# A change to a kernel

A Trainium2 kernel in raw Bass for eight cores. Each change is traced through the code before it is run; then its result is given, and at the end why.

## The inputs

From the reference program:

~~~python
D_MODEL = 1024
BATCH = 1
SEQ = 16384
DEPTH = 1
DEC_BATCH = 128
DEC_SEQ = 8
PAST_LEN = 16384
N_HEADS = 16
N_KV_HEADS = 4
HEAD_DIM = D_MODEL // N_HEADS
GROUP = N_HEADS // N_KV_HEADS
ATTN_WIDTH = N_HEADS * HEAD_DIM
KV_WIDTH = N_KV_HEADS * HEAD_DIM
WINDOW = 128
BLOCK = 128
ROPE_THETA = 10000.0
CONV_WIDTH = D_MODEL
CONV_K = 3
N_META = 16
EPS = 1e-6
NEG_INF = -1e30
IN_SIZES = (ATTN_WIDTH, KV_WIDTH, KV_WIDTH, ATTN_WIDTH,
            CONV_WIDTH, CONV_WIDTH, CONV_WIDTH, CONV_WIDTH, D_MODEL, D_MODEL)
IN_WIDTH = sum(IN_SIZES)
def setup_inputs(seed: int = 0) -> dict:
    key = jax.random.key(seed)
    ks = jax.random.split(key, 16)
    f32 = jnp.float32
    nrm = lambda k, shape, scale=1.0: jax.random.normal(k, shape, f32) * scale
    return {
        'x_prompt': nrm(ks[0], (BATCH, SEQ, D_MODEL)),
        'x_sample': nrm(ks[1], (DEC_BATCH, DEC_SEQ, D_MODEL)),
        'cache_k': nrm(ks[2], (DEPTH, DEC_BATCH, WINDOW, N_KV_HEADS, HEAD_DIM)),
        'cache_v': nrm(ks[3], (DEPTH, DEC_BATCH, WINDOW, N_KV_HEADS, HEAD_DIM)),
        'state_conv': nrm(ks[4], (DEPTH, DEC_BATCH, CONV_K - 1, CONV_WIDTH)),
        'meta_tokens': nrm(ks[5], (N_META, D_MODEL)),
        'norm_w': 1.0 + nrm(ks[6], (DEPTH, D_MODEL), 0.02),
        'w_in': nrm(ks[7], (DEPTH, D_MODEL, IN_WIDTH), D_MODEL ** -0.5),
        'q_norm_w': 1.0 + nrm(ks[8], (DEPTH, HEAD_DIM), 0.02),
        'k_norm_w': 1.0 + nrm(ks[9], (DEPTH, HEAD_DIM), 0.02),
        'sinks': nrm(ks[10], (DEPTH, N_HEADS)),
        'conv_w': nrm(ks[11], (DEPTH, CONV_K, CONV_WIDTH), CONV_K ** -0.5),
        'w_proj_a': nrm(ks[12], (DEPTH, ATTN_WIDTH, D_MODEL), ATTN_WIDTH ** -0.5),
        'w_proj_b': nrm(ks[13], (DEPTH, CONV_WIDTH, D_MODEL), CONV_WIDTH ** -0.5),
        'w_out': nrm(ks[14], (DEPTH, D_MODEL, D_MODEL), D_MODEL ** -0.5),
    }
~~~

## The kernel

This version passes the check below. Parts that the changes do not touch are left out, as marked.

~~~python
import contextlib
import itertools
import numpy as np
import concourse.bass as bass
import concourse.mybir as mybir
from concourse.bass_utils import run_bass_kernel_spmd
F32 = mybir.dt.float32
BF16 = mybir.dt.bfloat16
AF = mybir.ActivationFunctionType
ALU = mybir.AluOpType
AX = mybir.AxisListType
D = 1024
NCORES = 8
NSEQ = 16
EPS = 1e-6
PAST_LEN = 16384
N_META = 16
IN_W = 8704
OFF = {"q": 0, "k": 1024, "v": 1280, "za": 1536, "b": 2560, "c": 3584, "h": 4608,
       "zb": 5632, "ga": 6656, "gb": 7680}
SAMPLE, HALO, NU = 16, 17, 18
TOK = NU * 128
XU = [SAMPLE, HALO] + list(range(16))
NX = len(XU)
QU = [SAMPLE] + list(range(16))
QITEMS = [("kv", u) for u in XU] + [("q0", u) for u in QU] + [("q1", u) for u in QU]
NQ = len(QITEMS)
QLAG = 3
NQB = 4
Q_WEIGHT = {"kv": 1.0, "q0": 2.0, "q1": 2.0}
TILES = [(2048, 128, 130)] + [(t * 512, 512, 512) for t in range(4)]
NB = 8 * len(TILES)
MITEMS = [(j, 1) for j in range(8)] + [(j, t) for j in range(8) for t in range(2, 5)]
NM = len(MITEMS)
CONV_END, M_RATE = 11, 1.6
PRE_J, Q_J = 2, 7
ITEMS = [(0, 0), (0, 1), (1, 0), (1, 1)] + [(j, t) for t in range(2, 5) for j in range(PRE_J)]
ITEMS += [(j, t) for j in range(PRE_J, 8) for t in range(5)]
ITEM = {jt: k for k, jt in enumerate(ITEMS)}
K_PRE, K_Q = PRE_J * 5, Q_J * 5
KINDS = ("c", "h", "zb", "b")
STEPS = [(u, gp) for u in [SAMPLE] + list(range(16)) for gp in range(2)]
NS = len(STEPS)
NF = 2 + 32
LEAD = 3
RING = 8
FA_SHARE = 11
Q_SMALL = 0.6
Q_FULL_TILES = (4 + Q_SMALL) * (Q_J - PRE_J) - 2.2
def fill_of(i):
    f = i + LEAD
    return f if 0 <= f < NF else None
def make_plan():
    plan = []
    due = []
    def add(*ev):
        plan.append(ev)
        for d in list(due):
            d[0] -= 1
            if d[0] <= 0:
                due.remove(d)
                plan.append(d[1])
    def conv(k, e):
        add("B", k, e)
        if k < NB and ITEMS[k][1] == 4 and 4 * ITEMS[k][0] + e not in (26, 27):
            due.append([2, ("W", 4 * ITEMS[k][0] + e + RING)])
    def steps():
        for k in range(NB + (K_Q == NB)):
            for e in range(4 if k < NB else 3):
                yield k, e
    todo = steps()
    plan += [("W", 0), ("W", 1)]
    after = {(0, e): 2 + e for e in range(4)}
    for t in range(2, 5):
        k = ITEM[1, t - 1]
        for n, ke in enumerate(((k - 1, 2), (k - 1, 3), (k, 0), (k, 1))):
            after[ke] = 2 + 4 * (t - 1) + n
    add("X", 0)
    plan += [("W", 2), ("W", 3)]
    add("X", 1)
    for k, e in itertools.islice(todo, 4 * K_PRE):
        conv(k, e)
        if (k, e) in after:
            x = after[k, e]
            add("X", x)
            if x == 3:
                plan += [("W", ch) for ch in range(4, RING)]
            if x in (10, 14):
                add("L", "wq%d" % (x // 4 - 2))
    add("L", "masks")
    t, load, full = 0, 0.0, 0
    weight = [Q_WEIGHT[q[0]] for q in QITEMS] + [1.0] * QLAG
    total = sum(weight)
# ... lines 94 to 108 left out
    def merge():
        for m, (j, t) in enumerate(MITEMS):
            for e in range(4):
                yield "M", m, e
            if m < 8:
                yield "M4", j
    def merged(ev):
        add(*ev)
        if ev[0] == "M4":
            for e in range(4):
                due.append([1 + e, ("W", 32 + 4 * ev[1] + e + RING)])
        elif ev[1] >= 8 and MITEMS[ev[1]][1] == 4 and MITEMS[ev[1]][0] < 6:
            due.append([2, ("W", 64 + 4 * MITEMS[ev[1]][0] + ev[2] + RING)])
    todo_m = merge()
    conv_w = sum(1.0 if ITEMS[k][1] else 0.25 for k in range(K_Q, NB) for _ in range(4))
    conv_rate = conv_w / (CONV_END + LEAD + 1)
    room = 0.0
    for i in range(-LEAD, NS + 3):
        room += conv_rate if i <= CONV_END else M_RATE
        slot = []
# ... lines 129 to 142 left out
        for n, ev in enumerate(slot):
# ... lines 144 to 146 left out
                conv(*ev[1:])
            else:
                merged(ev)
        if len(slot) < 2:
            add("PV", i - 1)
        if i == 5:
            plan.extend([("W", 34), ("W", 35)])
        if i == CONV_END:
            for ke in todo:
                conv(*ke)
    for ev in todo_m:
        if ev[0] == "M" and ev[2] == 0 and ("ALONE",) not in plan:
            plan.append(("ALONE",))
# ... lines 160 to 166 left out
def build_program():
    nc = bass.Bass("TRN2", target_bir_lowering=False)
    def din(name, shape):
        return nc.dram_tensor(name, shape, F32, kind="ExternalInput").ap()
    def dout(name, shape):
        return nc.dram_tensor(name, shape, F32, kind="ExternalOutput").ap()
# ... lines 173 to 200 left out
    BASE = 16512
    R1 = 145600
    R2 = R1 + 13696
    def sb(name, off, shape, dt=F32):
        return nc.alloc_sbuf_tensor_at("s_" + name, shape, dt, offset=BASE + off)
    plan = make_plan()
    M_ALONE = next(ev[1] for ev in plan[plan.index(("ALONE",)):] if ev[0] == "M")
    shared = [ev for ev in plan[:plan.index(("ALONE",))] if ev[0] in ("M", "M4")]
    with contextlib.ExitStack() as st:
        def sem(name):
            return st.enter_context(nc.semaphore("s_" + name))
        pair = [st.enter_context(nc.psum_tensor("p_pair%d" % i, [128, 2, 512], F32)) for i in range(4)]
        def bank(i):
            return pair[i // 2][:, i % 2, :]
        def bank_bf(i, n):
            return bank(i).bitcast(BF16)[:, 0:n * 128].rearrange("p (a b) -> p a b", b=128)
        def conv_bank(k, e):
            return (6, 7, 0, 1)[e] if k < K_Q else (6, 5, 6, 5)[e]
        def merge_bank(*ev):
            if ev in shared:
                return bank((6, 5)[shared.index(ev) % 2])
            return bank(2 * ev[2] + ev[1] % 2)
        XT_BANK, Q_BANK = (4, 5), (2, 3, 4, 5)
        SC, PVO, ZA_BANK = pair[0], pair[1], (4, 7)
        xnT = sb("xnT", 0, [128, 8, TOK], BF16)
# ... lines 226 to 240 left out
        mhalf = sb("mhalf", 110016, [128, 1])
        cpo = sb("cpo", 109856, [128, 8, 2])
        convh = sb("convh", 109920, [128, 8, 3])
        KT = sb("KT", 110592, [128, NU, 2, 128], BF16)
        V65 = sb("V65", 119808, [128, NU, 4, 65], BF16)
        ring = [sb("ring%d" % i, 129216 + 2048 * i, [128, 8, 128], BF16) for i in range(RING)]
        xbuf = [sb("xbuf%d" % i, 80384 + 4096 * i, [128, D]) for i in range(4)]
        xnb = [sb("xnb%d" % i, 96768 + 2048 * i, [128, D], BF16) for i in range(2)]
        nwb = sb("nwb", 100864, [128, D])
        cbuf = sb("cbuf", R1, [128, 520])
        ybuf = sb("ybuf", R1 + 2080, [128, 512])
        gbuf = sb("gbuf", R1 + 4128, [128, 512])
        ubuf = [sb("ubuf%d" % i, R1 + 6176 + 2080 * i, [128, 514]) for i in range(3)]
        us = [sb("us%d" % i, R1 + 12416 + 640 * i, [128, 16, 10]) for i in range(2)]
        cso = stT
        wqkv = [sb("wqkv%d" % i, R2 + 8192 * i, [128, 8, 512], BF16) for i in range(2)]
        rot = sb("rot", R2 + 16384, [128, NU, 2, 64])
        QO = R2 + 25600
# ... lines 259 to 263 left out
        vf = sb("vf", QO + 23552, [128, 256])
        tabk = sb("tabk", 96768, [128, NU, 2, 64])
        wza = [sb("wza%d" % i, R2 + 2048 * i, [128, 8, 128], BF16) for i in range(8)]
        ckT = sb("ckT", R2 + 16384, [128, 2, NSEQ, 128], BF16)
        V65c = sb("V65c", R2 + 24576, [128, NSEQ, 4, 65], BF16)
        za = [sb("za%d" % i, R2 + (32896, 16384)[i], [128, 8, 256]) for i in range(2)]
        za_s = sb("za_s", 129216 + 2 * 2048, [128, 8, 128])
        PT = [sb("PT%d" % i, R2 + 41088 + 4096 * i, [128, 2, 2, 512], BF16) for i in range(2)]
        th = sb("th", R2 + 49280, [128, 512])
        oT = [sb("oT%d" % i, R2 + (16384, 24576)[i // 2] + 1024 * (i % 2), [128, 4, 128], BF16) for i in range(4)]
        onb = [sb("onb%d" % i, R2 + 51328 + 1024 * i, [128, 4, 128], BF16) for i in range(2)]
        mix_s = sb("mix_s", R1 + 8192, [128, 8, 128], BF16)
        mix_0 = sb("mix_0", R1, [128, 8, 512], BF16)
# ... lines 277 to 281 left out
        xo = [sb("xo%d" % i, 110592 + 4096 * i, [128, D]) for i in range(4)]
        xo += [sb("xo%d" % (i + 4), 4096 * i, [128, D]) for i in range(9)]
        NXO = len(xo)
        d_nw, d_cw, d_const, d_rot, d_id, d_copy = sem("nw_full"), sem("convw_full"), sem("const_full"), sem("rot_full"), sem("id_full"), sem("copied")
        d_x = [sem("x%d_full" % i) for i in range(4)]
        d_wq = [sem("wqkv%d_full" % i) for i in range(3)]
        d_ring = [sem("ring%d_full" % i) for i in range(RING)]
        d_ck, d_mask, d_wza, d_wo = sem("cache_full"), sem("masks_full"), sem("wza_full"), sem("wo_full")
        d_kv = {15: sem("kv15_stored"), SAMPLE: sem("kv16_stored")}
        d_conv = sem("conv_stored")
        d_xo = [sem("xo%d_full" % i) for i in range(NXO)]
        d_y = [sem("y%d_stored" % i) for i in range(NXO)]
        s_xsq, s_xln, s_xrt, s_xn, s_xtr, s_xev = (sem("x_squared"), sem("x_mean"), sem("x_rinv"), sem("x_normed"),
# ... lines 295 to 301 left out
        s_cev, s_u, s_y0, s_y1, s_y2, s_y3 = (sem("c_evicted"), sem("u_done"), sem("tap2"), sem("tap1"), sem("tap0"),
                                              sem("conv_b"))
        s_usin, s_car, s_e1, s_e2, s_sz, s_g, s_ob = (sem("state_in"), sem("carried"), sem("zb_exp"), sem("zb_log"),
                                                      sem("zb_sig"), sem("zb_gate"), sem("ob_done"))
        s_cpo, s_cso, s_half = sem("conv_p_out"), sem("conv_s_out"), sem("half_taps")
# ... lines 307 to 314 left out
        def ucol(u):
            return slice(u * 128, (u + 1) * 128)
        def heads(ap, n):
            return ap[:, 0:n * 64].rearrange("p (h d) -> p h d", d=64)
        def halves(ap):
            return ap.rearrange("p (h t d) -> p h t d", t=2, d=32)
        def products(n):
            return tCS[n % 2][:, :, 0:n_heads(n) * 64]
        def n_heads(n):
            return 4 if QITEMS[n][0] == "kv" else 8
        def next_u(k):
            j, t = ITEMS[k]
            return ubuf[ITEM[j, t + 1] % 3]
        def n_carry(k):
            j, t = ITEMS[k]
            return len([i for i in range(ITEM[j, t - 1] + 1) if ITEMS[i][1] in (1, 2, 3)])
        def wait_turned(e, n):
            for i in range(n, max(n - NQB, -1), -1):
                e.wait_ge(d_qT[i % NQB], 16 * (i // NQB + 1))
        def consumed(*ev):
            if ev[0] == "M4":
                return s_ps, ev[1] + 1
            return (s_sa, s_m1, s_sb, s_m2)[ev[2]], ev[1] + 1
        def mix_of(u):
            if u == SAMPLE:
                return mix_s[:]
            return mix_0[:, :, ucol(u)] if u < 4 else mix_1[:, :, ucol(u - 4)]
        def turned(n):
            return oT[n if n < 2 else 2 + n % 2]
        def sync_program(e):
            def load_x(i):
                if i >= 4:
                    e.wait_ge(s_xn, i - 3)
                e.dma_start(out=xbuf[i % 4][:], in_=xin[XU[i] * 128:(XU[i] + 1) * 128, :]).then_inc(d_x[i % 4], 16)
            load_x(0)
            e.dma_start(out=nwb[:], in_=norm_w.unsqueeze(0).broadcast_to([128, D])).then_inc(d_nw, 16)
            load_x(1)
            e.dma_start(out=convw[:], in_=conv_w).then_inc(d_cw, 16)
# ... lines 353 to 356 left out
            for dst, src in ((wqk[:, 0, :], qnw.unsqueeze(0).broadcast_to([128, 64])),
                             (wqk[:, 1, :], knw.unsqueeze(0).broadcast_to([128, 64])),
                             (esink[:], sinks.unsqueeze(0).broadcast_to([128, 16])),
                             (esink_s[:], sinks_s)):
                e.dma_start(out=dst, in_=src).then_inc(d_const, 16)
            for ev in plan:
                if ev[0] == "Q" and NX <= ev[1] < NX + 2 * NSEQ:
# ... lines 364 to 384 left out
            def load_xo(i):
                e.dma_start(out=xo[i % NXO][:], in_=xin[QU[i] * 128:(QU[i] + 1) * 128, :]).then_inc(d_xo[i % NXO], 16)
# ... lines 387 to 406 left out
        def tensor_program(e):
            e.wait_ge(d_id, 16)
            for ev in plan:
                if ev[0] == "X":
                    i = ev[1]
                    e.wait_ge(s_xn, i + 1)
                    if i >= 2:
                        e.wait_ge(s_xev, i - 1)
                    tp = bank_bf(XT_BANK[i % 2], 8)
                    for k in range(8):
                        ins = e.transpose(out=tp[:, k, :], in_=xnb[i % 2][:, k * 128:(k + 1) * 128], identity=ident[:])
                    ins.then_inc(s_xtr, 1)
                elif ev[0] == "B" and ev[1] < NB:
                    _, k, ty = ev
                    j, t = ITEMS[k]
                    c0, w, wh = TILES[t]
                    ch = 4 * j + ty
                    if t == 0:
                        e.wait_ge(d_ring[ch % RING], 16 * (ch // RING + 1))
                    if ty == 0 and k < K_PRE:
                        e.wait_ge(s_xev, 2 + 4 * t)
                    if k == K_Q and ty == 1:
                        e.wait_ge(s_rp, NQ)
                        e.wait_ge(s_ssum, NQ)
                    elif k > K_Q and ty < 2:
                        e.wait_ge((s_g, s_y3)[ty], k)
                    elif k >= K_Q and ty >= 2:
                        e.wait_ge((s_cev, s_u)[ty - 2], k + 1)
                    elif k > 0:
                        e.wait_ge((s_cev, s_u, s_g, s_y3)[ty], k)
                    width = wh if ty < 2 else w
                    o = bank(conv_bank(k, ty))[:, 0:width]
                    for kk in range(8):
                        ins = e.matmul(o, lhsT=ring[ch % RING][:, kk, :], rhs=xnT[:, kk, c0:c0 + width],
                                       start=(kk == 0), stop=(kk == 7))
                    ins.then_inc(s_b[ty], 1)
                elif ev[0] == "Q":
                    t = ev[1]
                    if t < NQ:
                        kind, u = QITEMS[t]
# ... lines 447 to 455 left out
                        for k in range(8):
                            ins = e.matmul(bank(Q_BANK[t % 4]), lhsT=xnT[:, k, ucol(u)], rhs=wqkv[w % 2][:, k, :],
                                           start=(k == 0), stop=(k == 7))
                        ins.then_inc(s_qmm, 1)
                elif ev[0] in ("S0", "S1") and 0 <= ev[1] < NS:
                    i, kb = ev[1], int(ev[0][1])
# ... lines 462 to 503 left out
                elif ev[0] == "PV" and 0 <= ev[1] < NS:
# ... lines 505 to 524 left out
                    else:
                        for g2 in range(2):
                            for c in range(4):
                                for kb in range(2):
                                    ku = u if kb == 1 else (HALO if u == 0 else u - 1)
                                    ins = e.matmul(PVO[:, g2, c * 65:(c + 1) * 65],
                                                   lhsT=pk[kb][:, g2, c * 128:(c + 1) * 128],
                                                   rhs=V65[:, ku, 2 * gp + g2, :], start=(kb == 0), stop=(kb == 1))
                    ins.then_inc(s_pv, 1)
                elif ev[0] == "M4":
                    j = ev[1]
                    g = shared.index(ev)
                    e.wait_ge(*consumed(*shared[g - 2]))
                    for n, src in enumerate((xnT, xnT, qT, obT)):
                        ty = (0, 2, 1, 3)[n]
                        for k in range(8):
                            ins = e.matmul(merge_bank(*ev)[:, n * 128:(n + 1) * 128],
                                           lhsT=ring[(4 * j + ty) % RING][:, k, :], rhs=src[:, k, 2048:2176],
                                           start=(k == 0), stop=(k == 7))
                    ins.then_inc(s_ms, 1)
                elif ev[0] == "M" and ev[1] < NM:
                    _, m, ty = ev
                    j, t = MITEMS[m]
                    c0 = TILES[t][0]
                    ch = (32 if m < 8 else 64) + 4 * j + ty
                    if t < 3:
                        e.wait_ge(d_ring[ch % RING], 16 * (ch // RING + 1))
                    if ty == 1:
                        e.wait_ge(s_gate, 2 + 8 * t)
                    elif ty == 3:
                        e.wait_ge(s_ob, ITEM[7, t] + 1)
                    if ev in shared:
                        g = shared.index(ev)
                        if g >= 2:
                            e.wait_ge(*consumed(*shared[g - 2]))
                        else:
                            e.wait_ge((s_g, s_y3)[g], NB)
                    elif m < M_ALONE + 2:
                        if ty == 0:
# ... lines 564 to 573 left out
                        e.wait_ge(s_m1, m - 1)
                    elif ty == 2:
                        e.wait_ge(s_sb, m - 1)
                    else:
                        e.wait_ge(s_m2, m - 1)
                    for k in range(8):
                        ins = e.matmul(merge_bank(*ev), lhsT=ring[ch % RING][:, k, :],
                                       rhs=(xnT, qT, xnT, obT)[ty][:, k, c0:c0 + 512], start=(k == 0), stop=(k == 7))
                    ins.then_inc((s_ga, s_pa, s_gb, s_pb)[ty], 1)
            e.wait_ge(d_wo, 32)
            e.wait_ge(s_mixs, 8)
            for i in range(17):
                u = QU[i]
                if i >= 5:
                    e.wait_ge(s_mix, NM - 3 + u // 4)
                for h in range(2):
# ... lines 590 to 594 left out
                    for k in range(8):
                        ins = e.matmul(bank(n % 8), lhsT=mix_of(u)[:, k, :], rhs=wo[:, k, h * 512:(h + 1) * 512],
                                       start=(k == 0), stop=(k == 7))
                    ins.then_inc(s_o, 1)
        def scalar_program(e):
            def square_x(i):
                e.wait_ge(d_x[i % 4], 16 * (i // 4 + 1))
                if i >= 2:
                    e.wait_ge(s_xtr, i - 1)
                    e.wait_ge(s_xn, i - 1)
                    e.wait_ge(s_xrt, i - 1)
                e.activation(out=xnb[i % 2][:], in_=xbuf[i % 4][:], func=AF.Square, scale=1.0 / 32,
                             accum_out=ssx[i % 2][:]).then_inc(s_xsq, 1)
# ... lines 608 to 610 left out
            for ev in plan:
                if ev[0] == "X":
                    i = ev[1]
                    e.wait_ge(s_xtr, i + 1)
                    e.copy(out=xnT[:, :, ucol(XU[i])], in_=bank_bf(XT_BANK[i % 2], 8)).then_inc(s_xev, 1)
                    if i == 1:
                        square_x(2)
                    if 1 <= i < NX - 2:
                        square_x(i + 2)
                elif ev[0] == "B" and ev[1] < NB and ev[2] == 0:
# ... lines 621 to 623 left out
                    if t == 0:
                        if k == 0:
                            e.wait_ge(d_cw, 32)
                        elif j >= 2:
                            e.wait_ge(s_y2, ITEM[j - 2, 0] + 1)
                        e.copy(out=us[j % 2][:, :, 0:2], in_=stT[:, 16 * j:16 * j + 16, :]).then_inc(s_usin, 1)
                    if k > 0:
                        e.wait_ge(s_u, k)
                    e.wait_ge(s_b[0], k + 1)
                    e.copy(out=cbuf[:, 0:wh], in_=bank(conv_bank(k, 0))[:, 0:wh]).then_inc(s_cev, 1)
                elif ev[0] == "B" and ev[1] < NB and ev[2] == 2:
                    k = ev[1]
                    j, t = ITEMS[k]
                    w = TILES[t][1]
                    cw = convw if k < K_Q else convh
                    if k > 0:
                        e.wait_ge(s_ob, k)
                        if ITEMS[k - 1][1] in (1, 2, 3):
                            e.wait_ge(s_y2, k)
                            e.copy(out=next_u(k - 1)[:, 0:2], in_=ubuf[(k - 1) % 3][:, 512:514]).then_inc(s_car, 1)
                    z = bank(conv_bank(k, 2))[:, 0:w]
                    if k < K_PRE:
                        e.wait_ge(s_b[2], k + 1)
                        e.activation(out=gbuf[:, 0:w], in_=z, func=AF.Silu).then_inc(s_g, 1)
                    e.wait_ge(s_u, k + 1)
                    if k == K_Q:
                        e.wait_ge(s_half, 1)
                    if t == 0:
                        e.activation(out=ybuf[:, 0:128].rearrange("p (s t) -> p s t", t=8), in_=us[j % 2][:, :, 2:10],
                                     func=AF.Copy, scale=cw[:, j, 2:3]).then_inc(s_y0, 1)
                    else:
                        e.activation(out=ybuf[:], in_=ubuf[k % 3][:, 2:514], func=AF.Copy,
                                     scale=cw[:, j, 2:3]).then_inc(s_y0, 1)
                    if K_PRE <= k < K_Q:
                        e.wait_ge(s_b[2], k + 1)
                        e.activation(out=gbuf[:, 0:w], in_=z, func=AF.Exp, scale=-1.0).then_inc(s_e1, 1)
                        e.wait_ge(s_e1, k - K_PRE + 1)
                        e.activation(out=gbuf[:, 0:w], in_=gbuf[:, 0:w], func=AF.Ln, bias=1.0).then_inc(s_e2, 1)
                        e.wait_ge(s_e2, k - K_PRE + 1)
                        e.activation(out=gbuf[:, 0:w], in_=gbuf[:, 0:w], func=AF.Exp, scale=-1.0).then_inc(s_sz, 1)
                    elif k >= K_Q:
                        e.wait_ge(s_b[2], k + 1)
                        e.activation(out=gbuf[:, 0:w], in_=z, func=AF.Tanh, scale=0.5).then_inc(s_sz, 1)
                    if t == 0:
                        e.wait_ge(s_usin, j + 1)
                        e.copy(out=cso[:, 16 * j:16 * j + 16, :], in_=us[j % 2][:, :, 8:10]).then_inc(s_cso, 1)
                    elif t == 4:
                        e.copy(out=cpo[:, j, :], in_=ubuf[k % 3][:, 512:514]).then_inc(s_cpo, 1)
                elif ev[0] == "Q":
                    t = ev[1]
                    if t == 0:
                        e.preload_act_table_set("natural_log_exp_and_others")
                    if t < NQ:
                        n = t
# ... lines 678 to 681 left out
                        if n >= 2:
                            e.wait_ge(s_ssum, n - 1)
                        e.activation(out=sq[n % 2][:, 0:w], in_=acc[:, 0:w], func=AF.Square).then_inc(s_sq, 1)
                        if kind == "kv":
                            if n == 0:
                                e.wait_ge(s_ones, 1)
                            if u in (15, SAMPLE):
                                if u == 15:
                                    e.wait_ge(d_kv[SAMPLE], 32 * NSEQ)
                                e.copy(out=vf[:], in_=acc[:, 256:512]).then_inc(s_vf, 1)
                            e.copy(out=V65[:, u, :, 0:64],
                                   in_=acc[:, 256:512].rearrange("p (g d) -> p g d", d=64)).then_inc(s_v, 1)
# ... lines 694 to 724 left out
                elif ev[0] == "FB" and fill_of(ev[1]) is not None:
                    f = fill_of(ev[1])
                    e.wait_ge(s_za, f + 1)
                    if f >= 1:
                        e.wait_ge(s_zg, f)
                    e.activation(out=th[:], in_=bank(ZA_BANK[f % 2]), func=AF.Tanh, scale=0.5).then_inc(s_th, 1)
                elif ev[0] == "M4":
                    j = ev[1]
# ... lines 733 to 735 left out
                    e.activation(out=sgs[:].rearrange("p a b -> p (a b)"), in_=merge_bank(*ev)[:, 0:256],
                                 func=AF.Tanh, scale=0.5).then_inc(s_ss, 1)
                elif ev[0] == "M" and ev[1] < NM and ev[2] in (0, 2):
                    _, m, ty = ev
                    if m == 0:
                        e.wait_ge(s_ob, NB)
                    if m >= 2:
                        e.wait_ge(s_mix, m - 1)
                    if ty == 0:
                        e.wait_ge(s_ga, m + 1)
                        e.activation(out=sga[m % 2][:], in_=merge_bank(*ev), func=AF.Tanh, scale=0.5).then_inc(s_sa, 1)
                    else:
                        e.wait_ge(s_gb, m + 1)
                        e.activation(out=sgb[m % 2][:], in_=merge_bank(*ev), func=AF.Tanh, scale=0.5).then_inc(s_sb, 1)
        def vector_program(e):
            def norm_x(i):
                e.wait_ge(s_xrt, i + 1)
                e.scalar_tensor_tensor(out=xnb[i % 2][:], in0=xbuf[i % 4][:], scalar=rsx[i % 2][:, 0:1], in1=nwb[:],
                                       op0=ALU.mult, op1=ALU.mult).then_inc(s_xn, 1)
            def taps_of(k):
                j, t = ITEMS[k]
                if t == 0:
                    return ([us[j % 2][:, :, i:i + 8] for i in range(2)],
                            ybuf[:, 0:128].rearrange("p (s t) -> p s t", t=8))
                return [ubuf[k % 3][:, i:i + 512] for i in range(2)], ybuf[:]
            def mask_scores(i):
                u, _ = STEPS[i]
                p = PT[i % 2]
                e.wait_ge(s_exp, 2 * i + 2)
                if u == SAMPLE:
                    v = p[:, 0, :, :].rearrange("p g (a t) -> p (g a) t", t=8)
                    e.tensor_tensor(out=v, in0=v, in1=cmask[:].unsqueeze(1).broadcast_to([128, 128, 8]), op=ALU.mult)
                    mk = masks[:, 3, :].rearrange("p (s t) -> p s t", t=8).unsqueeze(2).broadcast_to([128, 16, 4, 8])
                    for g2 in range(2):
                        v = p[:, 1, g2, :].rearrange("p (s c t) -> p s c t", c=4, t=8)
                        ins = e.tensor_tensor(out=v, in0=v, in1=mk, op=ALU.mult)
                else:
                    mk = masks[:, 1:3, :][:, ::-1, :] if u == 0 else masks[:, 0:2, :]
                    v = p[:].rearrange("p k g (a t) -> p k (g a) t", t=128)
                    ins = e.tensor_tensor(out=v, in0=v, in1=mk.unsqueeze(2).broadcast_to([128, 2, 8, 128]), op=ALU.mult)
                ins.then_inc(s_msk, 1)
            def taps_w(k):
                return convw if k < K_Q else convh
            def first_tap(k):
                j, t = ITEMS[k]
                tap, yv = taps_of(k)
                e.wait_ge(s_y0, k + 1)
                if t == 0:
                    e.wait_ge(s_usin, j + 1)
                elif t >= 2:
                    e.wait_ge(s_car, n_carry(k))
                e.scalar_tensor_tensor(out=yv, in0=tap[1], scalar=taps_w(k)[:, j, 1:2], in1=yv, op0=ALU.mult,
                                       op1=ALU.add).then_inc(s_y1, 1)
            def last_tap(k):
                tap, yv = taps_of(k)
                e.wait_ge(s_y1, k + 1)
                e.scalar_tensor_tensor(out=yv, in0=tap[0], scalar=taps_w(k)[:, ITEMS[k][0], 0:1], in1=yv,
                                       op0=ALU.mult, op1=ALU.add).then_inc(s_y2, 1)
            def gate_zb(k):
                w = TILES[ITEMS[k][1]][1]
                z = bank(conv_bank(k, 2))[:, 0:w]
                e.wait_ge(s_sz, k - K_PRE + 1)
                if k < K_Q:
                    e.tensor_tensor(out=gbuf[:, 0:w], in0=gbuf[:, 0:w], in1=z, op=ALU.mult).then_inc(s_g, 1)
                else:
                    e.scalar_tensor_tensor(out=gbuf[:, 0:w], in0=gbuf[:, 0:w], scalar=1.0, in1=z, op0=ALU.add,
                                           op1=ALU.mult).then_inc(s_g, 1)
            def times_b(k):
                w = TILES[ITEMS[k][1]][1]
                e.wait_ge(s_b[3], k + 1)
                e.wait_ge(s_y2, k + 1)
                e.tensor_tensor(out=ybuf[:, 0:w], in0=ybuf[:, 0:w], in1=bank(conv_bank(k, 3))[:, 0:w],
                                op=ALU.mult).then_inc(s_y3, 1)
            def gate_conv(k):
                j, t = ITEMS[k]
                c0, w, _ = TILES[t]
                e.wait_ge(s_y3, k + 1)
                e.wait_ge(s_g, k + 1)
                if k == K_PRE:
                    e.wait_ge(s_xtr, NX)
                elif k == ITEM[5, 0]:
                    e.wait_ge(s_rp, NX)
                e.tensor_tensor(out=obT[:, j, c0:c0 + w], in0=ybuf[:, 0:w], in1=gbuf[:, 0:w], op=ALU.mult).then_inc(s_ob, 1)
            def make_u(k):
                j, t = ITEMS[k]
                hp = bank(conv_bank(k, 1))
                e.wait_ge(s_cev, k + 1)
                e.wait_ge(s_b[1], k + 1)
                if k >= 3:
                    e.wait_ge(s_y2, k - 2)
                if t == 0:
                    if k == 0:
                        e.wait_ge(d_cw, 32)
                        e.tensor_scalar(out=convh[:], in0=convw[:], scalar1=0.5, scalar2=None,
                                        op0=ALU.mult).then_inc(s_half, 1)
                    e.tensor_tensor(out=us[j % 2][:, :, 2:10], in0=cbuf[:, 0:128].rearrange("p (s t) -> p s t", t=8),
                                    in1=hp[:, 0:128].rearrange("p (s t) -> p s t", t=8), op=ALU.mult)
                    if k >= 2:
                        e.wait_ge(s_y2, k - 1)
                    e.tensor_tensor(out=next_u(k)[:, 0:2], in0=cbuf[:, 128:130], in1=hp[:, 128:130],
                                    op=ALU.mult).then_inc(s_u, 1)
                else:
                    e.tensor_tensor(out=ubuf[k % 3][:, 2:514], in0=cbuf[:, 0:512], in1=hp, op=ALU.mult).then_inc(s_u, 1)
            def gate_attention(n):
                u, gp = STEPS[n]
                e.wait_ge(d_oT[n % 2], 16 * (n // 2 + 1))
                if u == SAMPLE:
                    e.wait_ge(s_zg, 2)
                    e.tensor_tensor(
                        out=qT[:, 4 * gp:4 * gp + 4, 2048:2176].rearrange("p c (s t) -> p c s t", t=8),
                        in0=turned(n)[:].rearrange("p a b -> p (a b)").rearrange("p (s c t) -> p c s t", c=4, t=8),
                        in1=za_s[:, 4 * gp:4 * gp + 4, :].rearrange("p c (s t) -> p c s t", t=8),
                        op=ALU.mult).then_inc(s_gate, 1)
                else:
                    half = u // 2
                    e.wait_ge(s_zg, 2 + 4 * half + 4)
                    zc = (u % 2) * 128
                    e.tensor_tensor(out=qT[:, 4 * gp:4 * gp + 4, ucol(u)], in0=turned(n)[:],
                                    in1=za[half % 2][:, 4 * gp:4 * gp + 4, zc:zc + 128], op=ALU.mult).then_inc(s_gate, 1)
            def gate_tile(f):
                e.wait_ge(s_th, f + 1)
# ... lines 857 to 866 left out
                e.scalar_tensor_tensor(out=dst, in0=th[:], scalar=1.0, in1=bank(ZA_BANK[f % 2]), op0=ALU.add,
                                       op1=ALU.mult).then_inc(s_zg, 1)
            def gate_a(m):
                e.wait_ge(s_sa, m + 1)
                e.wait_ge(s_pa, m + 1)
                e.scalar_tensor_tensor(out=sga[m % 2][:], in0=sga[m % 2][:], scalar=1.0, in1=merge_bank("M", m, 1),
                                       op0=ALU.add, op1=ALU.mult).then_inc(s_m1, 1)
            def gate_b(m):
                e.wait_ge(s_sb, m + 1)
                e.wait_ge(s_pb, m + 1)
                e.scalar_tensor_tensor(out=sgb[m % 2][:], in0=sgb[m % 2][:], scalar=1.0, in1=merge_bank("M", m, 3),
                                       op0=ALU.add, op1=ALU.mult).then_inc(s_m2, 1)
            def mix(m):
                j, t = MITEMS[m]
                dst = mix_0[:, j, :] if t == 1 else mix_1[:, j, (t - 2) * 512:(t - 1) * 512]
                e.wait_ge(s_m1, m + 1)
                e.wait_ge(s_m2, m + 1)
                e.tensor_tensor(out=dst, in0=sga[m % 2][:], in1=sgb[m % 2][:], op=ALU.add).then_inc(s_mix, 1)
            e.wait_ge(d_nw, 16)
            norm_x(0)
            for ev in plan:
# ... lines 888 to 1001 left out
                elif ev[0] == "PV" and 0 <= ev[1] < NS:
# ... lines 1003 to 1016 left out
                    e.tensor_tensor(out=onb[n % 2][:].rearrange("p c (g d) -> p g c d", d=64), in0=o[:, :, :, 0:64],
                                    in1=dn.unsqueeze(3).broadcast_to([128, 2, 4, 64]), op=ALU.mult).then_inc(s_on, 1)
                elif ev[0] == "M4":
                    gate_b(ev[1])
                    mix(ev[1])
                    e.wait_ge(s_ss, ev[1] + 1)
                    e.scalar_tensor_tensor(out=sgs[:].rearrange("p a b -> p (a b)"),
                                           in0=sgs[:].rearrange("p a b -> p (a b)"), scalar=1.0,
                                           in1=merge_bank(*ev)[:, 256:512], op0=ALU.add, op1=ALU.mult).then_inc(s_ps, 1)
                elif ev[0] == "M":
                    _, m, ty = ev
# ... lines 1028 to 1043 left out
                    xv = xo[i % NXO][:, h * 512:(h + 1) * 512]
                    e.wait_ge(s_o, n + 1)
                    e.scalar_tensor_tensor(out=xv, in0=bank(n % 8), scalar=0.5, in1=xv, op0=ALU.mult,
                                           op1=ALU.add).then_inc(s_ya, 1)
        def gpsimd_program(e):
            def load_w(ch):
                old = ch - RING
                if 0 <= old < 32:
                    e.wait_ge(s_b[old % 4], ITEM[old // 4, 4] + 1)
                elif 32 <= old < 64:
                    e.wait_ge(s_ms, (old - 32) // 4 + 1)
                elif old >= 64:
                    e.wait_ge((s_ga, s_pa, s_gb, s_pb)[old % 4], 8 + 3 * ((old - 64) // 4 + 1))
                if ch in (34, 35):
                    e.wait_ge(s_gate, 2)
                if ch < 4:
                    if ch >= 2:
                        e.wait_ge(s_xn, 1)
                elif ch < RING:
                    e.wait_ge(s_xn, 4)
                src = wb_d[ch] if ch < 32 else wg_d[ch % 32]
                e.dma_start(out=ring[ch % RING][:].rearrange("p k n -> p (k n)"), in_=src).then_inc(d_ring[ch % RING], 16)
            def load_wq(i):
                if i == 2:
                    e.wait_ge(s_qmm, NX)
                else:
                    e.wait_ge(s_xn, (10, 14)[i])
                for h in range(2):
                    e.dma_start(out=wqkv[i % 2][:, 4 * h:4 * h + 4, :],
                                in_=wq_d[i, :, 4 * h:4 * h + 4, :]).then_inc(d_wq[i], 16)
            def load_wza(i):
                e.dma_start(out=wza[i][:].rearrange("p k n -> p (k n)"), in_=wza_d[i]).then_inc(d_wza, 16)
            def root_x(i):
                e.wait_ge(s_xsq, i + 1)
                if i >= 2:
                    e.wait_ge(s_xn, i - 1)
                e.tensor_scalar(out=rsx[i % 2][:], in0=ssx[i % 2][:], scalar1=1.0, scalar2=EPS, op0=ALU.mult,
                                op1=ALU.add).then_inc(s_xln, 1)
                e.wait_ge(s_xln, i + 1)
                e.tensor_tensor(out=rsx[i % 2][:], in0=rsx[i % 2][:], in1=mhalf[:], op=ALU.pow).then_inc(s_xrt, 1)
# ... lines 1084 to 1135 left out
def _rot(pos):
    inv = np.power(np.float32(10000.0), -np.arange(32, dtype=np.float32) * np.float32(2.0 / 64)).astype(np.float32)
    ang = (pos.reshape(-1, 1).astype(np.float32) * inv[None, :]).astype(np.float32)
    c = np.cos(ang.astype(np.float64)).astype(np.float32)
    s = np.sin(ang.astype(np.float64)).astype(np.float32)
    tab = np.stack([np.concatenate([c, c], 1), np.concatenate([s, -s], 1)], 1)
    return np.ascontiguousarray(tab.reshape(NU, 128, 2, 64).transpose(1, 0, 2, 3))
def _halo_order():
    return np.concatenate([[126, 127], np.arange(126)])
# ... lines 1145 to 1164 left out
def _chunks(w, cols):
    w = w[:, cols].reshape(8, 128, len(cols) // 128, 128)
    return np.ascontiguousarray(w.transpose(2, 1, 0, 3)).reshape(-1, 128, 1024)
def _wide(w):
    return np.ascontiguousarray(w.reshape(8, 128, -1).transpose(1, 0, 2))
_PROGRAM = None
# ... lines 1171 to 1220 left out
def kernel(**inputs):
    global _PROGRAM
    in_maps = make_in_maps(**inputs)
    if _PROGRAM is None:
        _PROGRAM = build_program()
# ... lines 1226 to 1239 left out
~~~

## The check

Each version is built for the chip and then run in the instruction-level simulator with its race detector on. The run must end, and the outputs must be finite and agree with the reference within bounds. A version can fail by a data race, a semaphore race, a deadlock, NaN or inf, wrong values, a read of memory that it has not written, or a refusal by the build. The simulator fills memory that was never written with NaN and refuses most reads of bytes that still belong to an earlier tile. The race detector takes semaphore waits and drains, with what follows from them, as order. Queue order serves between TensorE's matmuls and transposes, except in the row-tile case below; on another engine it does not order a compute instruction's write after an earlier compute instruction's read, whatever the distance. It also counts as data races, when nothing orders them, two engines on one PSUM bank and 32-partition quadrant, reads included; two matmuls from different row tiles of one tiling mode into one bank and quadrant; and two Pool instructions in which different Q7 cores both read or both write the same 16 partitions, the cores being counted from each operand's start partition. A wait on an engine's compute instruction covers its earlier compute instructions. Most reads of SBUF or PSUM bytes last written under another tensor's name are refused, padding included.

## Change 1, to the kernel above

~~~diff
--- before.py
+++ after.py
@@ -33,8 +33,8 @@
 MITEMS = [(j, 1) for j in range(8)] + [(j, t) for j in range(8) for t in range(2, 5)]
 NM = len(MITEMS)
 CONV_END, M_RATE = 11, 1.6
-PRE_J, Q_J = 2, 7
-ITEMS = [(0, 0), (0, 1), (1, 0), (1, 1)] + [(j, t) for t in range(2, 5) for j in range(PRE_J)]
+PRE_J, Q_J = 3, 7
+ITEMS = [(0, 0), (0, 1), (1, 0), (1, 1), (2, 0), (2, 1)] + [(j, t) for t in range(2, 5) for j in range(PRE_J)]
 ITEMS += [(j, t) for j in range(PRE_J, 8) for t in range(5)]
 ITEM = {jt: k for k, jt in enumerate(ITEMS)}
 K_PRE, K_Q = PRE_J * 5, Q_J * 5
@@ -43,7 +43,15 @@
 NS = len(STEPS)
 NF = 2 + 32
 LEAD = 3
+LATE_W = (34, 35)
 RING = 8
+NPRE = 4 * PRE_J
+def slot(ch):
+    return ch if ch < NPRE else (ch - NPRE) % RING
+def slot_use(ch):
+    return 1 if ch < NPRE else (ch - NPRE) // RING + (2 if slot(ch) < NPRE else 1)
+def slot_next(ch):
+    return ch + NPRE if ch < RING else None if ch < NPRE else ch + RING
 FA_SHARE = 11
 Q_SMALL = 0.6
 Q_FULL_TILES = (4 + Q_SMALL) * (Q_J - PRE_J) - 2.2
@@ -62,8 +70,10 @@
                 plan.append(d[1])
     def conv(k, e):
         add("B", k, e)
-        if k < NB and ITEMS[k][1] == 4 and 4 * ITEMS[k][0] + e not in (26, 27):
-            due.append([2, ("W", 4 * ITEMS[k][0] + e + RING)])
+        if k < NB and ITEMS[k][1] == 4:
+            new = slot_next(4 * ITEMS[k][0] + e)
+            if new is not None and new not in LATE_W:
+                due.append([2, ("W", new)])
     def steps():
         for k in range(NB + (K_Q == NB)):
             for e in range(4 if k < NB else 3):
@@ -72,7 +82,7 @@
     plan += [("W", 0), ("W", 1)]
     after = {(0, e): 2 + e for e in range(4)}
     for t in range(2, 5):
-        k = ITEM[1, t - 1]
+        k = ITEM[PRE_J - 1, t - 1]
         for n, ke in enumerate(((k - 1, 2), (k - 1, 3), (k, 0), (k, 1))):
             after[ke] = 2 + 4 * (t - 1) + n
     add("X", 0)
@@ -84,7 +94,9 @@
             x = after[k, e]
             add("X", x)
             if x == 3:
-                plan += [("W", ch) for ch in range(4, RING)]
+                plan += [("W", ch) for ch in range(4, 8)]
+            elif x == 5:
+                plan += [("W", ch) for ch in range(8, NPRE)]
             if x in (10, 14):
                 add("L", "wq%d" % (x // 4 - 2))
     add("L", "masks")
@@ -116,9 +128,9 @@
         add(*ev)
         if ev[0] == "M4":
             for e in range(4):
-                due.append([1 + e, ("W", 32 + 4 * ev[1] + e + RING)])
+                due.append([1 + e, ("W", slot_next(32 + 4 * ev[1] + e))])
         elif ev[1] >= 8 and MITEMS[ev[1]][1] == 4 and MITEMS[ev[1]][0] < 6:
-            due.append([2, ("W", 64 + 4 * MITEMS[ev[1]][0] + ev[2] + RING)])
+            due.append([2, ("W", slot_next(64 + 4 * MITEMS[ev[1]][0] + ev[2]))])
     todo_m = merge()
     conv_w = sum(1.0 if ITEMS[k][1] else 0.25 for k in range(K_Q, NB) for _ in range(4))
     conv_rate = conv_w / (CONV_END + LEAD + 1)
@@ -150,7 +162,7 @@
         if len(slot) < 2:
             add("PV", i - 1)
         if i == 5:
-            plan.extend([("W", 34), ("W", 35)])
+            plan.extend([("W", ch) for ch in LATE_W])
         if i == CONV_END:
             for ke in todo:
                 conv(*ke)
@@ -244,9 +256,10 @@
         KT = sb("KT", 110592, [128, NU, 2, 128], BF16)
         V65 = sb("V65", 119808, [128, NU, 4, 65], BF16)
         ring = [sb("ring%d" % i, 129216 + 2048 * i, [128, 8, 128], BF16) for i in range(RING)]
-        xbuf = [sb("xbuf%d" % i, 80384 + 4096 * i, [128, D]) for i in range(4)]
-        xnb = [sb("xnb%d" % i, 96768 + 2048 * i, [128, D], BF16) for i in range(2)]
-        nwb = sb("nwb", 100864, [128, D])
+        ring += [sb("ring%d" % (RING + i), R2 + 29696 + 2048 * i, [128, 8, 128], BF16) for i in range(NPRE - RING)]
+        xbuf = [sb("xbuf%d" % i, 84736 + 4096 * i, [128, D]) for i in range(4)]
+        xnb = [sb("xnb%d" % i, 101120 + 2048 * i, [128, D], BF16) for i in range(2)]
+        nwb = sb("nwb", R2 + 37888, [128, D])
         cbuf = sb("cbuf", R1, [128, 520])
         ybuf = sb("ybuf", R1 + 2080, [128, 512])
         gbuf = sb("gbuf", R1 + 4128, [128, 512])
@@ -267,7 +280,7 @@
         ckT = sb("ckT", R2 + 16384, [128, 2, NSEQ, 128], BF16)
         V65c = sb("V65c", R2 + 24576, [128, NSEQ, 4, 65], BF16)
         za = [sb("za%d" % i, R2 + (32896, 16384)[i], [128, 8, 256]) for i in range(2)]
-        za_s = sb("za_s", 129216 + 2 * 2048, [128, 8, 128])
+        za_s = sb("za_s", 129216 + 2048 * slot(LATE_W[0]), [128, 8, 128])
         PT = [sb("PT%d" % i, R2 + 41088 + 4096 * i, [128, 2, 2, 512], BF16) for i in range(2)]
         th = sb("th", R2 + 49280, [128, 512])
         oT = [sb("oT%d" % i, R2 + (16384, 24576)[i // 2] + 1024 * (i % 2), [128, 4, 128], BF16) for i in range(4)]
@@ -285,7 +298,7 @@
         d_nw, d_cw, d_const, d_rot, d_id, d_copy = sem("nw_full"), sem("convw_full"), sem("const_full"), sem("rot_full"), sem("id_full"), sem("copied")
         d_x = [sem("x%d_full" % i) for i in range(4)]
         d_wq = [sem("wqkv%d_full" % i) for i in range(3)]
-        d_ring = [sem("ring%d_full" % i) for i in range(RING)]
+        d_ring = [sem("ring%d_full" % i) for i in range(NPRE)]
         d_ck, d_mask, d_wza, d_wo = sem("cache_full"), sem("masks_full"), sem("wza_full"), sem("wo_full")
         d_kv = {15: sem("kv15_stored"), SAMPLE: sem("kv16_stored")}
         d_conv = sem("conv_stored")
@@ -322,9 +335,11 @@
             return tCS[n % 2][:, :, 0:n_heads(n) * 64]
         def n_heads(n):
             return 4 if QITEMS[n][0] == "kv" else 8
+        def u_of(k):
+            return ubuf[ITEMS[k][0] if k < K_PRE else k % 3]
         def next_u(k):
             j, t = ITEMS[k]
-            return ubuf[ITEM[j, t + 1] % 3]
+            return u_of(ITEM[j, t + 1])
         def n_carry(k):
             j, t = ITEMS[k]
             return len([i for i in range(ITEM[j, t - 1] + 1) if ITEMS[i][1] in (1, 2, 3)])
@@ -422,7 +437,7 @@
                     c0, w, wh = TILES[t]
                     ch = 4 * j + ty
                     if t == 0:
-                        e.wait_ge(d_ring[ch % RING], 16 * (ch // RING + 1))
+                        e.wait_ge(d_ring[slot(ch)], 16 * slot_use(ch))
                     if ty == 0 and k < K_PRE:
                         e.wait_ge(s_xev, 2 + 4 * t)
                     if k == K_Q and ty == 1:
@@ -437,7 +452,7 @@
                     width = wh if ty < 2 else w
                     o = bank(conv_bank(k, ty))[:, 0:width]
                     for kk in range(8):
-                        ins = e.matmul(o, lhsT=ring[ch % RING][:, kk, :], rhs=xnT[:, kk, c0:c0 + width],
+                        ins = e.matmul(o, lhsT=ring[slot(ch)][:, kk, :], rhs=xnT[:, kk, c0:c0 + width],
                                        start=(kk == 0), stop=(kk == 7))
                     ins.then_inc(s_b[ty], 1)
                 elif ev[0] == "Q":
@@ -539,7 +554,7 @@
                         ty = (0, 2, 1, 3)[n]
                         for k in range(8):
                             ins = e.matmul(merge_bank(*ev)[:, n * 128:(n + 1) * 128],
-                                           lhsT=ring[(4 * j + ty) % RING][:, k, :], rhs=src[:, k, 2048:2176],
+                                           lhsT=ring[slot(32 + 4 * j + ty)][:, k, :], rhs=src[:, k, 2048:2176],
                                            start=(k == 0), stop=(k == 7))
                     ins.then_inc(s_ms, 1)
                 elif ev[0] == "M" and ev[1] < NM:
@@ -548,7 +563,7 @@
                     c0 = TILES[t][0]
                     ch = (32 if m < 8 else 64) + 4 * j + ty
                     if t < 3:
-                        e.wait_ge(d_ring[ch % RING], 16 * (ch // RING + 1))
+                        e.wait_ge(d_ring[slot(ch)], 16 * slot_use(ch))
                     if ty == 1:
                         e.wait_ge(s_gate, 2 + 8 * t)
                     elif ty == 3:
@@ -577,7 +592,7 @@
                     else:
                         e.wait_ge(s_m2, m - 1)
                     for k in range(8):
-                        ins = e.matmul(merge_bank(*ev), lhsT=ring[ch % RING][:, k, :],
+                        ins = e.matmul(merge_bank(*ev), lhsT=ring[slot(ch)][:, k, :],
                                        rhs=(xnT, qT, xnT, obT)[ty][:, k, c0:c0 + 512], start=(k == 0), stop=(k == 7))
                     ins.then_inc((s_ga, s_pa, s_gb, s_pb)[ty], 1)
             e.wait_ge(d_wo, 32)
@@ -640,7 +655,7 @@
                         e.wait_ge(s_ob, k)
                         if ITEMS[k - 1][1] in (1, 2, 3):
                             e.wait_ge(s_y2, k)
-                            e.copy(out=next_u(k - 1)[:, 0:2], in_=ubuf[(k - 1) % 3][:, 512:514]).then_inc(s_car, 1)
+                            e.copy(out=next_u(k - 1)[:, 0:2], in_=u_of(k - 1)[:, 512:514]).then_inc(s_car, 1)
                     z = bank(conv_bank(k, 2))[:, 0:w]
                     if k < K_PRE:
                         e.wait_ge(s_b[2], k + 1)
@@ -652,7 +667,7 @@
                         e.activation(out=ybuf[:, 0:128].rearrange("p (s t) -> p s t", t=8), in_=us[j % 2][:, :, 2:10],
                                      func=AF.Copy, scale=cw[:, j, 2:3]).then_inc(s_y0, 1)
                     else:
-                        e.activation(out=ybuf[:], in_=ubuf[k % 3][:, 2:514], func=AF.Copy,
+                        e.activation(out=ybuf[:], in_=u_of(k)[:, 2:514], func=AF.Copy,
                                      scale=cw[:, j, 2:3]).then_inc(s_y0, 1)
                     if K_PRE <= k < K_Q:
                         e.wait_ge(s_b[2], k + 1)
@@ -668,7 +683,7 @@
                         e.wait_ge(s_usin, j + 1)
                         e.copy(out=cso[:, 16 * j:16 * j + 16, :], in_=us[j % 2][:, :, 8:10]).then_inc(s_cso, 1)
                     elif t == 4:
-                        e.copy(out=cpo[:, j, :], in_=ubuf[k % 3][:, 512:514]).then_inc(s_cpo, 1)
+                        e.copy(out=cpo[:, j, :], in_=u_of(k)[:, 512:514]).then_inc(s_cpo, 1)
                 elif ev[0] == "Q":
                     t = ev[1]
                     if t == 0:
@@ -757,7 +772,7 @@
                 if t == 0:
                     return ([us[j % 2][:, :, i:i + 8] for i in range(2)],
                             ybuf[:, 0:128].rearrange("p (s t) -> p s t", t=8))
-                return [ubuf[k % 3][:, i:i + 512] for i in range(2)], ybuf[:]
+                return [u_of(k)[:, i:i + 512] for i in range(2)], ybuf[:]
             def mask_scores(i):
                 u, _ = STEPS[i]
                 p = PT[i % 2]
@@ -823,6 +838,8 @@
                 e.wait_ge(s_b[1], k + 1)
                 if k >= 3:
                     e.wait_ge(s_y2, k - 2)
+                if k < K_PRE and t >= 2:
+                    e.wait_ge(s_car, n_carry(k))
                 if t == 0:
                     if k == 0:
                         e.wait_ge(d_cw, 32)
@@ -835,7 +852,7 @@
                     e.tensor_tensor(out=next_u(k)[:, 0:2], in0=cbuf[:, 128:130], in1=hp[:, 128:130],
                                     op=ALU.mult).then_inc(s_u, 1)
                 else:
-                    e.tensor_tensor(out=ubuf[k % 3][:, 2:514], in0=cbuf[:, 0:512], in1=hp, op=ALU.mult).then_inc(s_u, 1)
+                    e.tensor_tensor(out=u_of(k)[:, 2:514], in0=cbuf[:, 0:512], in1=hp, op=ALU.mult).then_inc(s_u, 1)
             def gate_attention(n):
                 u, gp = STEPS[n]
                 e.wait_ge(d_oT[n % 2], 16 * (n // 2 + 1))
@@ -1047,22 +1064,24 @@
                                            op1=ALU.add).then_inc(s_ya, 1)
         def gpsimd_program(e):
             def load_w(ch):
-                old = ch - RING
-                if 0 <= old < 32:
+                old = ch - NPRE if slot(ch) < NPRE and ch - NPRE < RING else ch - RING
+                if ch < NPRE:
+                    pass
+                elif old < 32:
                     e.wait_ge(s_b[old % 4], ITEM[old // 4, 4] + 1)
                 elif 32 <= old < 64:
                     e.wait_ge(s_ms, (old - 32) // 4 + 1)
                 elif old >= 64:
                     e.wait_ge((s_ga, s_pa, s_gb, s_pb)[old % 4], 8 + 3 * ((old - 64) // 4 + 1))
-                if ch in (34, 35):
+                if ch in LATE_W:
                     e.wait_ge(s_gate, 2)
                 if ch < 4:
                     if ch >= 2:
                         e.wait_ge(s_xn, 1)
-                elif ch < RING:
-                    e.wait_ge(s_xn, 4)
+                elif ch < NPRE:
+                    e.wait_ge(s_xn, 4 if ch < 8 else 6)
                 src = wb_d[ch] if ch < 32 else wg_d[ch % 32]
-                e.dma_start(out=ring[ch % RING][:].rearrange("p k n -> p (k n)"), in_=src).then_inc(d_ring[ch % RING], 16)
+                e.dma_start(out=ring[slot(ch)][:].rearrange("p k n -> p (k n)"), in_=src).then_inc(d_ring[slot(ch)], 16)
             def load_wq(i):
                 if i == 2:
                     e.wait_ge(s_qmm, NX)
~~~

### Trace

1. Hunks in order:
   - `PRE_J` goes from 2 to 3, and `ITEMS` gains (2,0),(2,1).
   - `LATE_W`, `NPRE`=12, `slot`, `slot_use` and `slot_next` are new.
   - `make_plan`: the W successors, the X anchors, W 8..11 after X 5, and `LATE_W`.
   - SBUF: `ring8..11` at R2+29696; `xbuf`, `xnb` and `nwb` moved; `za_s` placed by slot; twelve `d_ring` semaphores.
   - `u_of` replaces `ubuf[k % 3]` in carry, taps, `cpo` and `make_u`.
   - PE ring indices and waits go through `slot`/`slot_use`.
   - `make_u` gains a `s_car` wait.
   - `load_w` gets a new `old` and new early waits.

2. Item order. Items 0..5 are (0,0),(0,1),(1,0),(1,1),(2,0),(2,1). Then t=2 is k=6..8, t=3 is 9..11, t=4 is 12..14, and `K_PRE`=15. From there k=5j+t as before, so ITEM[6,4]=34 and `K_Q`=35 hold.

3. X anchors. X 2..5 follow B(0,0..3). For t=2, `k = ITEM[2,1]`=5 puts X 6..9 after B(4,2),(4,3),(5,0),(5,1). t=3 uses k=8 for X 10..13, and t=4 uses k=11 for X 14..17. `s_xev` must be 2+4t at ty=0: 6 at k=1, 10 at k=6, 14 at k=9, 18 at k=12. Each count is already issued by then, so no tile runs ahead of its tokens.

4. Does the local list `slot = []` in `make_plan` break the new function? The printed calls there are only to `slot_next`, which calls nothing, and `slot_use` resolves `slot` at module level. The shadowing does no harm.

5. Ring arithmetic. `slot(12)`=0 with use 2; `slot(20)`=0 with use 3; `slot(34)`=6 with use 22//8+2=4. Slot 6 receives ch 6, 18, 26, 34, which is four loads and 64 counts. Slots 8..11 are loaded once, and `slot_next` gives None for 8..11. At the end, ch 95 has slot 83%8=3 and use 12; slot 3 gets ch 3 and then 15, 23, ..., 95, that is 1+11=12.

6. `load_w` predecessors. ch 12..19 give old=0..7; ch 20 gives old=12. ch 12 waits `s_b[0]` ≥ ITEM[0,4]+1=13, the last user of ch 0. ch 20 waits ITEM[3,4]+1=20. ch 40 has old=32 and waits `s_ms` ≥1; ch 72 has old=64 and waits `s_ga` ≥11. Every reuse is ordered after its last matmul, and the PE wait on the previous fill precedes those matmuls, so one slot never has two DMAs in flight.

7. Are the loads issued in time? ch 8..11 come after X 5, before k=4. They wait `s_xn` ≥6, the same offset as the old "X 3, then `s_xn` ≥4". ch 12 is due two events after B(12,0), before B(15,0). ch 20..23 are due after k=19, before k=25. ch 34 and 35 are emitted at i=5, before the merge. No cycle shows in the printed order; Pool's dispatch itself is left out.

8. `za_s` sits at slot 6 and covers 4096 bytes, slots 6 and 7. These held ch 26 and 27, the channels it overlaid before at slots 2 and 3, and the next contents 34 and 35 wait `s_gate` ≥2. The guard in `gate_tile` is left out, but its old weights and ITEM numbers are unchanged.

9. New SBUF places. `ring8..11` cover R2+29696..37888 and `nwb` R2+37888..41984. `wqkv` ends at R2+16384, and `rot`, 18*2*64*4=9216 bytes, ends at R2+25600=QO. The overlap is first with Q scratch (QO up to `vf`'s end at R2+50176), whose addresses and first writes are partly left out; `V65c`, `za[0]` and `PT[0]` lie over these bytes too. Q events come after all of k=0..14 in the plan. A consumer of `s_qmm` follows every earlier matmul, since the Trainium skill's TensorE page has MATMULs complete in program order. X 17's transpose waited `s_xn` ≥18, so the last `nwb` read is also behind it. No Q scratch writer that skips `s_qmm` is printed.

10. `xbuf` is 84736..101120 and `xnb` 101120..105216. `tabk` spans 96768..105984 and now also meets `xbuf[2]`'s top and `xbuf[3]`. Its writer is left out; formerly it had to follow the last `xnb` transposes, and those follow every `norm_x`. The 4352-byte shift equals one `obT` row of 2176 bf16, fitting three pre-items. `obT`'s base is left out, but `gate_conv` at `K_PRE` waits `s_xtr` ≥18, which covers rows 3 onward.

11. `ubuf` in the first phase: buffer j belongs to j. `make_u(6)` writes `ubuf[0][:, 2:514]`. Earlier readers are the taps of k=1, covered by `s_y2` ≥4, and the carry, which now reads columns 512:514 and writes 0:2 of the same buffer. Can `make_u(6)` overwrite 512:514 first? The added wait has n_carry(6)=1, exactly k=1's carry. For k=9, items up to 6 with t in 1..3 are 1,3,5,6, giving 4. Carries increment in that order.

12. The carry's write of 0:2 at B(k,2) waits `s_y2` ≥k, so `last_tap(k-1)` has finished with columns 0 and 1. `first_tap` for t≥2 waits the same `s_car`. Could the new wait hang? The carry of k=6 sits on ScalarE at B(7,2), before the `s_cev` copy of k=9 that `make_u(9)` already awaits, so it adds no cycle.

13. Phase boundary. k=15 writes `next_u` = `ubuf[1][:, 0:2]`, last read by k=13's taps, and waits `s_y2` ≥14. `make_u(16)` writes columns 2:514; k=13's `cpo` copy precedes the `s_cev` ≥17 it awaits. k=17 takes `ubuf[2]` after k=14, with `s_y2` ≥15. All three are ordered.

14. `us[0]` is reused at k=4. `s_usin`'s copy waits `s_y2` ≥1. `make_u(4)` awaits `s_cev` ≥5, behind the k=0 `cso` copy on ScalarE, and `s_y2` ≥2. Both halves close.

15. Q pacing. `Q_FULL_TILES` becomes 4.6*4-2.2=16.2 and total load is 89, about 5.5 per tile. By k=25, about 9.2 tiles have passed, so the 18 kv items behind `s_rp` ≥18 are well done. The distribution loop is left out.

16. Weighing: no printed line leaves an access unordered or a count short. The riskiest new access is `make_u(6)` over the carry source in the same buffer, closed by `e.wait_ge(s_car, n_carry(k))`. Remaining doubt lies in the left-out Q scratch and `tabk` writers. The forecast is that the version passes.

Verdict before the run: it passes the check (chance of passing: 84 in 100).

### Result

The version passed the check.

## Why change 1 passed

A near version failed with a data race:

~~~text
RaceCondition: Single-core race (core 0)
WRITE(s_obT_45) without proper synchronization with prior op WRITE(s_xbuf1_82) that updates s_x1_full to 64, but this WRITE only waited on s_x1_full >= 48. The prior op is SDMA packets on HWDGE queue of SP (qSPDynamicHW) engines 0,1,2,3,4,5,6,7,8,9,10,11,12,13,14,15 (#16 on engine 0).
Prior Instruction I-183 :  SP DMACopy out=[dt.float32@s_xbuf1_82_set:[[1024, 128], [1, 1024]]] in=[dt.float32@xin_set+1441792:[[1024, 128], [1, 1024]]] queue=qSPDynamicHW mode=Copy oob_is_err=True cce_op=AluOpType.bypass single_packet=False ant_dge_precooked=True  update:S[s_x1_full]+=16
[cut]
~~~

From that version to this one:

~~~diff
--- before.py
+++ after.py
@@ -258,7 +258,7 @@
         ring = [sb("ring%d" % i, 129216 + 2048 * i, [128, 8, 128], BF16) for i in range(RING)]
         ring += [sb("ring%d" % (RING + i), R2 + 29696 + 2048 * i, [128, 8, 128], BF16) for i in range(NPRE - RING)]
-        xbuf = [sb("xbuf%d" % i, 80384 + 4096 * i, [128, D]) for i in range(4)]
-        xnb = [sb("xnb%d" % i, 96768 + 2048 * i, [128, D], BF16) for i in range(2)]
-        nwb = sb("nwb", 100864, [128, D])
+        xbuf = [sb("xbuf%d" % i, 84736 + 4096 * i, [128, D]) for i in range(4)]
+        xnb = [sb("xnb%d" % i, 101120 + 2048 * i, [128, D], BF16) for i in range(2)]
+        nwb = sb("nwb", R2 + 37888, [128, D])
         cbuf = sb("cbuf", R1, [128, 520])
         ybuf = sb("ybuf", R1 + 2080, [128, 512])
~~~

The easiest place to break is `obT` against the x staging buffers. `gate_conv` waits `e.wait_ge(s_xtr, NX)` only at `k == K_PRE`, so rows written before that item must not overlap `xbuf`, `xnb` or `nwb`. With `PRE_J` at 3, rows 0 to 2 are written early.

One `obT` row is 2176 bf16, 4352 bytes. The base is not printed, but the 4352-byte move from 80384 to 84736 is one row and fits a row 2 at 80384..84736. The line that keeps it right is `xbuf = [sb("xbuf%d" % i, 84736 + 4096 * i, ...`.

The near version has `xbuf` at 80384, where row 2 covers `xbuf0` and the first 256 bytes of `xbuf1`. Those 256 bytes are row 2's columns 2048 to 2175, so the racing write is likely k=4, item (2,0), though the printed part of the message does not give its instruction. The prior DMA raises `s_x1_full` to 64: load 13, source row 1408, `XU[13]`=11. The write had waited only for 48.

The deciding rule comes from code and message: a write over a DMA destination must be ordered after that DMA. With `PRE_J` 2, only rows 0 and 1 were early, ending at 80384. `nwb` moved too: after `xnb` it would span 105216..109312, while `obT` on the inferred base ends at 106496.

The trace in hindsight. The forecast was right. Step 10 decided it: `xbuf` at 84736 clears the early rows, and the `s_xtr` wait covers row 3 onward. It has the one false phrase, "fitting three pre-items": three rows (`PRE_J`=3) come before `K_PRE`, written by 15 items. Step 16 ranked `make_u(6)` as riskiest; the near run shows the `obT` overlap was a live hazard.

Steps 7, 8, 9, 10 and 15 rested partly on left-out lines: Pool's dispatch, the guard in `gate_tile`, the Q scratch writers, `obT`'s base and `tabk`'s writer, and the distribution loop. The pass settles those doubts for the simulator's check; no chip run is shown.

To carry over. When a change lets more output rows be written before the wait that frees staging buffers, compute where those rows end in bytes and check that every staging buffer starts beyond them or has been freed by another wait.
